# A change to a kernel

A Trainium2 kernel in raw Bass. Each change is traced through the code before it is run; then its result is given, and at the end why.

## The inputs

From the reference program:

~~~python
D_MODEL = 1024
BATCH = 1
SEQ = 256
DEPTH = 2
N_EVEN = (DEPTH + 1) // 2
N_ODD = DEPTH // 2
NORM_EPS = 1e-6
D_FF = 2816
CONV_WIDTH = D_MODEL // 2
CONV_GROUPS = 8
CONV_TAPS = 3
RWKV_WIDTH = D_MODEL - CONV_WIDTH
RWKV_HEAD = 64
RWKV_HEADS = RWKV_WIDTH // RWKV_HEAD
DECAY_RANK = 32
ICLR_RANK = 32
GATE_RANK = 96
RWKV_GN_EPS = 64e-5
RWKV_SHIFT_COLS = 3 * RWKV_WIDTH + DECAY_RANK + ICLR_RANK + GATE_RANK
EVEN_IN = 3 * CONV_WIDTH + RWKV_SHIFT_COLS
_RWKV_SPLITS = (RWKV_WIDTH, 2 * RWKV_WIDTH, 3 * RWKV_WIDTH,
                3 * RWKV_WIDTH + DECAY_RANK, 3 * RWKV_WIDTH + DECAY_RANK + ICLR_RANK)
MLA_HEADS = 8
Q_RANK = 384
KV_RANK = 256
NOPE_DIM = 128
ROPE_DIM = 64
V_DIM = 128
QK_DIM = NOPE_DIM + ROPE_DIM
ODD_IN = Q_RANK + KV_RANK + ROPE_DIM
ROPE_THETA = 10000.0
Q_BLOCK = 128
ATTN_SCALE = QK_DIM ** -0.5
N_MIXERS = 3
REL_BUCKETS = 32
REL_EXACT = REL_BUCKETS // 2
REL_MAX_DIST = 128
ATTN_HEADS = 16
HEAD_DIM = D_MODEL // ATTN_HEADS
CMP_STRIDE = 16
def setup_inputs(seed=0):
    out = dict(first_inputs(seed))
    for name, value in second_inputs(seed + 1).items():
        if name != "x":
            out[name + "_2"] = value
    return out
def setup_inputs(seed=0):
    import zlib
    import numpy as np
    out = dict(_drawn_inputs(seed))
    spreads = {}
    factors = {'rwkv_w_up': 3.251,
     'rwkv_k_k': 5.017,
     'rwkv_k_a': 8.0,
     'rwkv_ln_w': 8.0,
     'rwkv_ln_b': 6.703,
     'mla_q_a_norm': 8.0,
     'mla_kv_a_norm': 8.0,
     'mla_q_norm': 8.0,
     'mla_k_norm': 8.0,
     'nsa_cmp_pos_2': 3.92,
     'hgrn_norm_gain_2': 8.0,
     'hgrn_lb_2': 2.912}
    for name, (base, spread) in spreads.items():
        noise = np.random.default_rng([zlib.crc32(name.encode()), seed]).standard_normal(out[name].shape)
        drawn = base * np.exp(spread * noise) if base else spread * noise
        out[name] = __import__('jax').numpy.asarray(drawn.astype(out[name].dtype))
    for name, factor in factors.items():
        out[name] = (out[name] * factor).astype(out[name].dtype)
    return out
~~~

## The kernel

This version passes the check below. Parts that the changes do not touch are left out, as marked.

~~~python
from contextlib import ExitStack
import math
import numpy as np
import concourse.bass as bass
from concourse import mybir
ALU = mybir.AluOpType
ACT = mybir.ActivationFunctionType
AX = mybir.AxisListType
F32 = mybir.dt.float32
F32R = mybir.dt.float32r
I32 = mybir.dt.int32
U32 = mybir.dt.uint32
P = 128
T = 256
NT = T // P
D = 1024
# ... lines 17 to 19 left out
HALF = 512
# ... lines 21 to 26 left out
def build_program(nc, a, out, stop=None, start=None):
    ctx = ExitStack()
    with ctx:
# ... lines 30 to 40 left out
        xn = sb("xn", [P, NT, D])
        act_hi = sb("act_hi", [P, KC, T], F32R)
        act_lo = sb("act_lo", [P, KC, T], F32R)
        sg = sb("sg", [P, 2, T])
# ... lines 45 to 49 left out
        ident = sb("ident", [P, P])
# ... lines 51 to 59 left out
        level = sb("level", [P, 7, P])
        level0_t = sb("level0_t", [P, P])
        upper = sb("upper", [P, 2, P])
        small = sb("small", [P, 256])
        bank = [ctx.enter_context(nc.psum_tensor(f"bank{i}", [P, HALF], F32)) for i in range(8)]
# ... lines 65 to 76 left out
        pe_done = sem("pe_done")
        act_done = sem("act_done")
        dve_done = sem("dve_done")
        pool_done = sem("pool_done")
# ... lines 81 to 86 left out
        block = ctx.enter_context(nc.Block())
# ... lines 88 to 93 left out
        chain = {"pe": 0, "act": 0, "dve": 0, "pool": 0}
        npt = [0]
        def done(kind, ins):
            chain[kind] += 1
            ins.then_inc(done_of[kind], 1)
            return chain[kind]
        def V(dve, ins):
            dve.wait_ge(dve_done, done("dve", ins))
        def A(act, ins):
            act.wait_ge(act_done, done("act", ins))
        def G(pool, ins):
            pool.wait_ge(pool_done, done("pool", ins))
        def end_phase():
# ... lines 107 to 109 left out
            def _(pe):
                pe.drain().then_inc(phase_done, 1)
                pe.wait_ge(phase_done, n)
            @block.scalar
            def _(act):
                act.drain().then_inc(phase_done, 1)
                act.wait_ge(phase_done, n)
            @block.vector
            def _(dve):
                dve.drain().then_inc(phase_done, 1)
                dve.wait_ge(phase_done, n)
            @block.gpsimd
            def _(pool):
                pool.drain().then_inc(phase_done, 1)
                pool.wait_ge(phase_done, n)
        prime = sb("prime", [P, 1])
        @block.vector
        def _(dve):
            dve.memset(prime[:, :], 0.0).then_inc(a_lo_done, 2)
            dve.memset(neg_half[:, :], -0.5).then_inc(b_lo_done, 2)
        @block.gpsimd
        def _(pool):
            pool.nop().then_inc(a_used, 2)
            pool.nop().then_inc(b_used, 2)
            pool.nop().then_inc(h_done, 2)
            pool.nop().then_inc(pt_read, 2)
# ... lines 136 to 174 left out
        def _(dve):
            dve.memset(tab[32:33, :], -1e30).then_inc(bias_in, 1)
        @block.scalar
        def _(act):
            act.dma_start(tab[0:32, :], a["rel_bias_2"]).then_inc(p_loaded, 16)
            act.dma_start(onehot[:, :], a["c_onehot"]).then_inc(p_loaded, 16)
            act.dma_start(seen[:, :], a["c_seen"]).then_inc(p_loaded, 16)
# ... lines 182 to 185 left out
        def _(pool):
            pool.memset(prow[:, :, :], 0.0).then_inc(prow_zero, 1)
        @block.scalar
        def _(act):
            act.dma_start(ident[:, :], a["c_ident"]).then_inc(p_loaded, 16)
# ... lines 191 to 205 left out
        def _(dve):
            dve.wait_ge(pcol_in, 1)
            dve.tensor_copy(pcol[:, :, :], bank[0][:, 0:3 * P].rearrange("p (a b) -> p a b", a=3)
                            ).then_inc(pcol_done, 1)
        @block.vector
        def _(dve):
            dve.wait_ge(bias_done, 1)
            dve.tensor_scalar(bias_row[:, :], bank[1][0:16, 0:384], 8.0, None, ALU.mult).then_inc(bias_done, 1)
        @block.scalar
        def _(act):
            act.wait_ge(bias_done, 2)
            act.dma_start(bass.AP(scratch, 0, [[P * 512, 16], [513, P], [1, 384]]),
                          bias_row[:, :].unsqueeze(1).to_broadcast((16, P, 384))).then_inc(bias_stored, 16)
        x_loaded = sem("x_loaded")
        @block.sync
        def _(sp):
            sp.dma_start(x[:, :, :], a["x"][0].rearrange("(t p) d -> p t d", p=P)).then_inc(x_loaded, 16)
        @block.scalar
        def _(act):
            act.wait_ge(pcol_done, 1)
            act.wait_ge(x_loaded, 16)
        @block.gpsimd
        def _(pool):
            pool.wait_ge(x_loaded, 16)
# ... lines 230 to 236 left out
        def hi_pair(act, i, s, AW, A0):
# ... lines 238 to 240 left out
            act.activation(hi_a[:, slot, :, :], raw_a[:, slot, :, :], ACT.Copy).then_inc(a_hi_done, 1)
# ... lines 242 to 254 left out
        def _(act):
            hi_pair(act, 0, 0, (0, 0), 0)
        @block.vector
        def _(dve):
            lo_pair(dve, 0, 0, 0)
        def proj_T(source, npairs, dest, evac=None):
# ... lines 261 to 306 left out
            def _(pe):
                def products(i, s):
# ... lines 309 to 341 left out
            def _(act):
                for s in range(npairs):
                    hi_pair(act, 0, s + 1, AW, A0)
            @block.vector
            def _(dve):
                for s in range(npairs):
                    lo_pair(dve, 0, s + 1, A0)
# ... lines 349 to 366 left out
        def split_act(src, k0, n, ready_dve):
            box = []
            @block.scalar
            def _(act):
                act.wait_ge(dve_done, ready_dve)
                box.append(done("act", act.activation(act_hi[:, k0:k0 + n, :], src, ACT.Copy)))
            @block.vector
            def _(dve):
                dve.wait_ge(act_done, box[0])
                dve.tensor_tensor(act_lo[:, k0:k0 + n, :], src, act_hi[:, k0:k0 + n, :].bitcast(F32), ALU.subtract)
        def out_proj(w, scale):
            update_x(a_used, proj_rows(w, KC, D), scale)
        def update_x(used, ready, scale):
            @block.vector
            def _(dve):
                dve.wait_ge(used, ready)
                if x_free[0]:
                    dve.wait_ge(pool_done, x_free[0])
# ... lines 385 to 398 left out
        def pe_transposes(src, nk, waits=()):
# ... lines 400 to 402 left out
            def _(pe):
                for t, ws in enumerate(waits):
# ... lines 405 to 417 left out
            def _(act):
                for k in range(nk):
                    act.wait_ge(xpose_done, base + min(nk, 2 * (k // 2) + 2))
                    act.activation(act_hi[:, dst0 + k, :], view(k), ACT.Copy,
                                   scale=gain(k) if gain else 1.0).then_inc(xhi_done, 1)
# ... lines 423 to 431 left out
        def rms_norm_to_act(layer, which, barrier=False):
# ... lines 433 to 441 left out
            def _(dve):
                for t in range(NT):
                    dve.wait_ge(act_done, sq[t])
                    ms[t] = done("dve", dve.tensor_scalar(ssq[:, t:t + 1], ssq[:, t:t + 1], 1.0 / D, RMS_EPS,
                                                          ALU.mult, ALU.add))
            inverse_root(ms, rs)
            @block.vector
            def _(dve):
                dve.wait_ge(pool_done, rs[0])
                xs[0] = done("dve", dve.tensor_scalar(xn[:, 0, :], x[:, 0, :], rstd[:, 0:1], None, ALU.mult))
            @block.scalar
            def _(act):
                act.wait_ge(pool_done, rs[1])
                xs[1] = done("act", act.activation(xn[:, 1, :], x[:, 1, :], ACT.Copy, scale=rstd[:, 1:2]))
            transpose_split(lambda t, k: xn[:, t, k * P:k * P + P],
                            lambda k: pc("norm", (layer * 3 + which) * KC + k),
                            waits=([(dve_done, xs[0])], [(act_done, xs[1])]), barrier=barrier)
# ... lines 459 to 465 left out
        def layer_norm(layer, which, last=False):
# ... lines 467 to 471 left out
            def _(pool):
                if n > 1:
                    pool.wait_ge(pool_done, free)
# ... lines 475 to 490 left out
            def _(dve):
                for t in range(NT):
                    dve.wait_ge(pool_done, rs[t])
# ... lines 494 to 504 left out
            if last:
                @block.vector
                def _(dve):
                    dve.wait_ge(pool_done, x_free[0])
                    dve.tensor_tensor(x[:, :, :], x[:, :, :], ln_b[:, :].unsqueeze(1).to_broadcast((P, NT, D)), ALU.add)
# ... lines 510 to 522 left out
            def _(dve):
                for k in range(0, KC, 2):
                    two = slice(k, k + 2)
                    dve.wait_ge(act_done, scaled[k + 1])
# ... lines 527 to 531 left out
        def ffn(w_gate, w_up, w_down, scale, last_ffn=False):
# ... lines 533 to 554 left out
            def act_tile(act, i, s):
# ... lines 556 to 558 left out
                act.activation(hi_b[:, slot, :], raw_b[:, slot, :], ACT.Copy).then_inc(b_hi_done, 1)
                act.wait_ge(a_used, i * 2 + (A0 + s + 3))
                act.wait_ge(h_done, i * 2 + (T0 + s + 1))
                act.activation(sg[:, s % 2, :], bank[4 + s % 2][:, 0:T], ACT.Silu).then_inc(silu_done, 1)
# ... lines 563 to 612 left out
            def down(pe, i, s, first=False, last=False):
# ... lines 614 to 616 left out
                for t in range(NT):
                    tok = slice(t * P, t * P + P)
# ... lines 619 to 651 left out
        def conv_rwkv():
# ... lines 653 to 657 left out
            ar = piece(live, 4, 2, 2 * P)
            bt = piece(live + 2048, 4, T)
            kt = piece(live + 3072, 4, T)
            gate = piece(live + 4096, 4, T)
            vtok = piece(live + 5120, 2, HALF)
            bonus = piece(live + 6144, 4, T)
            bktok = piece(live + 7168, 2, HALF)
# ... lines 665 to 701 left out
            def _(act):
                act.wait_ge(dve_done, mixed[0])
                act.activation(dwa[0:32, :], dwa[0:32, :], ACT.Tanh)
                m["tanh"] = done("act", act.activation(dg[0:96, :], dg[0:96, :], ACT.Tanh, scale=0.5))
            @block.vector
            def _(dve):
                dve.wait_ge(act_done, m["tanh"])
                m["dg"] = done("dve", dve.tensor_scalar(dg[0:96, :], dg[0:96, :], 0.5, 0.5, ALU.mult, ALU.add))
# ... lines 710 to 726 left out
            def _(dve):
                half = small[:, 0:8]
                dve.tensor_scalar(half[:, 0:4], pcs("rwkv_w0", 4), 0.5, None, ALU.mult)
                m["half"] = done("dve", dve.tensor_scalar(half[:, 4:8], pcs("rwkv_a0", 4), 0.5, None, ALU.mult))
            ld, aa = tmp[0], tmp[1]
            @block.scalar
            def _(act):
                act.wait_ge(dve_done, m["half"])
                act.wait_ge(pe_done, m["lora"])
                for j, dst in ((0, ld), (1, aa)):
                    for i in range(4):
                        ins = act.activation(dst[:, i, :], bank[2 * j + i // 2][:, (i % 2) * T:(i % 2) * T + T], ACT.Tanh,
                                             bias=small[:, 4 * j + i:4 * j + i + 1], scale=0.5)
                act.activation(gate[:, 0:2, :], bank[6][:, :].rearrange("p (a t) -> p a t", a=2), ACT.Copy)
                act.activation(gate[:, 2:4, :], bank[7][:, :].rearrange("p (a t) -> p a t", a=2), ACT.Copy)
                act.wait_ge(pe_done, m["vtok"])
                act.activation(vtok[:, 0, :], bank[4][:, :], ACT.Copy)
                act.activation(vtok[:, 1, :], bank[5][:, :], ACT.Copy)
            end_phase()
# ... lines 746 to 748 left out
            t5 = xn[:, 1, :].rearrange("p (a t) -> p a t", a=4)
            t6 = xn[:, 0, :].rearrange("p (a t) -> p a t", a=4)
# ... lines 751 to 753 left out
            def _(dve):
                V(dve, dve.tensor_scalar(aa[:, :, :], aa[:, :, :], 0.5, 0.5, ALU.mult, ALU.add))
                V(dve, dve.tensor_scalar(ld[:, :, :], ld[:, :, :], 1.0, -0.5 * E05, ALU.add, ALU.mult))
# ... lines 757 to 760 left out
                for n in range(7):
                    dst = (sumA, sumB)[n % 2]
                    w = 1 << n
                    V(dve, dve.tensor_tensor(chunks(dst)[:, :, w:P], chunks(src)[:, :, w:P], chunks(src)[:, :, 0:P - w], ALU.add))
                    V(dve, dve.tensor_copy(chunks(dst)[:, :, 0:w], chunks(src)[:, :, 0:w]))
                    src = dst
                V(dve, dve.tensor_scalar(kh[:, :, :], aa[:, :, :], -1.0, None, ALU.add))
                for i in range(4):
                    V(dve, dve.tensor_scalar(kh[:, i, :], kh[:, i, :], pc("rwkv_k_a", i), 1.0, ALU.mult, ALU.add))
# ... lines 770 to 772 left out
                m["rkr"] = chain["dve"]
# ... lines 774 to 783 left out
            def from_banks(b):
                return [(bank[b + i][:, :].rearrange("p (a t) -> p a t", a=2), slice(2 * i, 2 * i + 2)) for i in range(2)]
            @block.vector
            def _(dve):
                dve.wait_ge(pe_done, m["kksum"])
                for src, at in from_banks(0):
                    last = done("dve", dve.tensor_scalar(t5[:, at, :], src, 1e-24, None, ALU.max))
                m["kkmax"] = last
            @block.scalar
            def _(act):
                act.wait_ge(dve_done, m["kkmax"])
                m["kknorm"] = done("act", act.activation(t5, t5, ACT.Sqrt))
            L = sumA
            cmid = chunks(L)[:, :, P // 2 - 1]
            cend = chunks(L)[:, :, P - 1]
            lab = t6
            @block.vector
            def _(dve):
                V(dve, dve.tensor_copy(small[:, 8:16], cmid))
                V(dve, dve.tensor_tensor(small[:, 16:24], cend, small[:, 8:16], ALU.subtract))
                V(dve, dve.tensor_tensor(sumB.rearrange("p a (c t) -> p (a c) t", c=2), chunks(L),
                                         small[:, 8:16].unsqueeze(2).to_broadcast((P, 8, P)), ALU.subtract))
                s2 = small[:, 16:24].rearrange("p (a c) -> p a c", c=2)[:, :, 0]
                s1 = small[:, 8:16].rearrange("p (a c) -> p a c", c=2)[:, :, 1]
                V(dve, dve.tensor_tensor(small[:, 24:28], s2, s1, ALU.add))
                m["logs"] = done("dve", dve.tensor_tensor(lab, sumB[:, :, :], ld[:, :, :], ALU.subtract))
                dve.wait_ge(act_done, m["kknorm"])
                V(dve, dve.reciprocal(t5, t5))
                V(dve, dve.tensor_tensor(kk[:, :, :], kk[:, :, :], t5, ALU.mult))
                dve.wait_ge(pe_done, m["rkrsum"])
                for src, at in from_banks(2):
                    V(dve, dve.tensor_tensor(bonus[:, at, :], src, v[:, at, :], ALU.mult))
            @block.scalar
            def _(act):
                act.wait_ge(dve_done, m["logs"])
                act.activation(small[:, 28:32], small[:, 24:28], ACT.Exp)
                for c in range(2):
                    tok = slice(c * P, c * P + P)
                    act.activation(ar[:, :, c, 0:P], lab[:, :, tok], ACT.Exp)
                    act.activation(ar[:, :, c, P:2 * P], sumB[:, :, tok], ACT.Exp)
                m["exps"] = done("act", act.activation(bt[:, :, :], sumB[:, :, :], ACT.Exp, scale=-1.0))
            @block.vector
            def _(dve):
                dve.wait_ge(act_done, m["exps"])
                V(dve, dve.tensor_tensor(kt[:, :, :], bt[:, :, :], kh[:, :, :], ALU.mult))
                V(dve, dve.tensor_tensor(bt[:, :, :], bt[:, :, :], kk[:, :, :], ALU.mult))
                V(dve, dve.tensor_tensor(bt[:, :, :], bt[:, :, :], aa[:, :, :], ALU.mult))
                for c in range(2):
                    tok = slice(c * P, c * P + P)
# ... lines 833 to 850 stand in the diff
                    for i in range(4):
                        ins = pe.transpose(bank[6 + j][:, i * P:i * P + P], src[:, i, 0:P], ident[:, :])
                m["bkt"] = done("pe", ins)
            @block.scalar
            def _(act):
# ... lines 856 to 1005 stand in the diff
            def _(pe):
                for i in range(2):
                    ins = pe.matmul(bank[i][:, :], block_ones[:, :], flat(yT[:, 2 * i:2 * i + 2, :]), start=True, stop=True)
                m["mu"] = done("pe", ins)
            @block.vector
            def _(dve):
                dve.wait_ge(pe_done, m["mu"])
                for src, at in from_banks(0):
                    V(dve, dve.scalar_tensor_tensor(yT[:, at, :], src, -1.0 / 64, yT[:, at, :], ALU.mult, ALU.add))
                m["sq"] = done("dve", dve.tensor_tensor(sq[:, :, :], yT, yT, ALU.mult))
            @block.tensor
            def _(pe):
                pe.wait_ge(dve_done, m["sq"])
                for i in range(2):
                    ins = pe.matmul(bank[2 + i][:, :], block_ones[:, :], flat(sq[:, 2 * i:2 * i + 2, :]), start=True, stop=True)
                m["var"] = done("pe", ins)
            @block.vector
            def _(dve):
                dve.wait_ge(pe_done, m["var"])
                for src, at in from_banks(2):
                    m["ve"] = done("dve", dve.tensor_scalar(rs[:, at, :], src, 1.0 / 64, 64e-5, ALU.mult, ALU.add))
            @block.scalar
            def _(act):
                act.wait_ge(dve_done, m["ve"])
                m["sd"] = done("act", act.activation(rs[:, :, :], rs[:, :, :], ACT.Sqrt))
            @block.vector
            def _(dve):
                dve.wait_ge(act_done, m["sd"])
                V(dve, dve.reciprocal(rs[:, :, :], rs[:, :, :]))
                V(dve, dve.tensor_tensor(yT, yT, rs[:, :, :], ALU.mult))
                for i in range(4):
                    V(dve, dve.tensor_scalar(yT[:, i, :], yT[:, i, :], pc("rwkv_ln_w", i), pc("rwkv_ln_b", i), ALU.mult, ALU.add))
                V(dve, dve.tensor_tensor(yT, yT, bonus[:, :, :], ALU.add))
                m["yg"] = done("dve", dve.tensor_tensor(yT, yT, gate[:, :, :], ALU.mult))
            split_act(yT, 4, 4, m["yg"])
            end_phase()
            out_proj(a["even_w_out"][0], 1.0)
        def mla():
            H, NOPE, ROPE, QR, KVR = 8, 128, 64, 384, 256
            QK = NOPE + ROPE
            m = {}
            qn = piece(0, NT, H, NOPE)
# ... lines 1048 to 1058 left out
            mask = piece(17280, 3 * P)
# ... lines 1060 to 1062 left out
            work = xn[:, :, :]
            misc_loaded = sem("mla_loaded")
            @block.gpsimd
            def _(pool):
                G(pool, pool.memset(mask, 0.0))
                for c in (0, 2):
                    v = mask[:, c * P:c * P + P]
                    ins = pool.affine_select(out=v, in_=v, compare_op=ALU.is_ge, fill=-1e30, base=0,
                                             pattern=[[-1, P]], channel_multiplier=1)
                m["mask"] = done("pool", ins)
            pos_i = small[:, 0:2].bitcast(I32)
# ... lines 1074 to 1078 left out
            def _(pool):
                for i, n in enumerate(("mla_q_norm", "mla_k_norm")):
                    pool.dma_start(rope_g[:, i, :], a[n][0:1, NOPE:QK].to_broadcast((P, ROPE))).then_inc(misc_loaded, 16)
                pool.dma_start(freq, a["c_inv_freq"].to_broadcast((P, 32))).then_inc(misc_loaded, 16)
# ... lines 1083 to 1085 left out
            def _(dve):
                dve.wait_ge(misc_loaded, 64)
                V(dve, dve.tensor_copy(small[:, 2:4], pos_i))
                for t in range(NT):
                    V(dve, dve.tensor_scalar(ang[:, t * 32:t * 32 + 32], freq, small[:, 2 + t:3 + t], None, ALU.mult))
                V(dve, dve.tensor_scalar(turns, ang, 1.0 / (2 * math.pi), None, ALU.mult))
                V(dve, dve.tensor_scalar(turns, turns, 12582912.0, None, ALU.add))
                V(dve, dve.tensor_scalar(turns, turns, -12582912.0, None, ALU.add))
# ... lines 1094 to 1096 left out
                for c in (c1, c2, c3):
                    V(dve, dve.scalar_tensor_tensor(ang, turns, -c, ang, ALU.mult, ALU.add))
# ... lines 1099 to 1101 left out
                m["arg"] = done("dve", dve.tensor_scalar(arg[:, 0:64], ang, math.pi / 2, None, ALU.add))
            @block.scalar
            def _(act):
                act.wait_ge(dve_done, m["arg"])
                act.activation(cs[:, :, :, :], arg.rearrange("p (a b c) -> p a b c", a=2, b=2), ACT.Sin)
            ready = proj_rows(a["odd_w_in"][0], KC, 704)
            @block.scalar
            def _(act):
# ... lines 1110 to 1113 left out
                act.wait_ge(act_done, m["cp"])
# ... lines 1115 to 1119 left out
            def _(dve):
                dve.wait_ge(act_done, m["ss"])
                dve.tensor_scalar(small[:, 0:2], small[:, 0:2], 1.0 / QR, RMS_EPS, ALU.mult, ALU.add)
                m["ms"] = done("dve", dve.tensor_scalar(small[:, 2:4], small[:, 2:4], 1.0 / KVR, RMS_EPS, ALU.mult, ALU.add))
            @block.gpsimd
            def _(pool):
                pool.wait_ge(dve_done, m["ms"])
                m["rs"] = done("pool", pool.tensor_tensor(out=small[:, 4:8], in0=small[:, 0:4], in1=neg_half[:, 0:4], op=ALU.pow))
            @block.vector
            def _(dve):
                dve.wait_ge(pool_done, m["rs"])
# ... lines 1131 to 1137 left out
            for g in range(2):
# ... lines 1139 to 1147 left out
                def _(dve):
                    dve.wait_ge(act_done, m["qs"])
# ... lines 1150 to 1190 left out
            def _(dve):
                dve.wait_ge(pool_done, m["hr"])
# ... lines 1193 to 1224 left out
            pe0, act0 = chain["pe"], chain["act"]
            @block.tensor
            def _(pe):
                for n, (src, dst, gain) in enumerate(jobs):
                    if n >= 4:
                        pe.wait_ge(act_done, act0 + n - 3)
# ... lines 1231 to 1235 left out
            def _(act):
                for n, (src, dst, gain) in enumerate(jobs):
                    act.wait_ge(pe_done, pe0 + n + 1)
# ... lines 1239 to 1243 left out
            def scores(h):
                @block.tensor
                def _(pe):
# ... lines 1247 to 1249 left out
                    for cols, t, n in parts:
                        tok = slice(t * P, t * P + P)
# ... lines 1252 to 1255 left out
                def _(dve):
                    if h == 0:
                        dve.wait_ge(pool_done, m["mask"])
                    dve.wait_ge(pe_done, m["s", h])
                    if h >= 2:
                        dve.wait_ge(pe_done, m["t", h - 2])
# ... lines 1262 to 1277 left out
                def _(dve):
                    dve.wait_ge(act_done, m["e", h])
# ... lines 1280 to 1284 left out
            def turn(h):
                @block.tensor
                def _(pe):
                    pe.wait_ge(dve_done, m["p", h])
                    if h >= 2:
                        pe.wait_ge(act_done, m["pt", h - 2])
# ... lines 1291 to 1294 left out
                def _(act):
                    act.wait_ge(pe_done, m["t", h])
                    if h >= 2:
                        act.wait_ge(pe_done, m["o", h - 2])
                    m["pt", h] = done("act", act.activation(prT[:, h % 2, :], bank[2 + h % 2][:, 0:3 * P], ACT.Copy))
            def values(h):
                @block.tensor
                def _(pe):
                    pe.wait_ge(act_done, m["pt", h])
# ... lines 1304 to 1309 left out
                def _(act):
                    act.wait_ge(pe_done, m["o", h])
                    m["hi", h] = done("act", act.activation(act_hi[:, h, :], bank[4 + h % 2][:, 0:T], ACT.Copy))
                @block.vector
                def _(dve):
                    dve.wait_ge(act_done, m["hi", h])
                    m["lo", h] = done("dve", dve.tensor_tensor(act_lo[:, h, :], bank[4 + h % 2][:, 0:T],
                                                               act_hi[:, h, :].bitcast(F32), ALU.subtract))
# ... lines 1318 to 1338 left out
        def nsa():
# ... lines 1340 to 1369 left out
            def _(dve):
                dve.wait_ge(act_done, m["g"])
                dve.tensor_scalar(gates[:, :, :], gates[:, :, :], 0.5, 0.5, ALU.mult, ALU.add)
# ... lines 1373 to 1401 left out
            def _(act):
                act.wait_ge(pe_done, m["hid"])
# ... lines 1404 to 1408 left out
            def _(pe):
                pe.wait_ge(act_done, m["gelu"])
# ... lines 1411 to 1417 left out
            def _(act):
                act.wait_ge(pe_done, m["kc"])
                act.activation(kcd[:, :], bank[3][:, 0:G4 * NCMP], ACT.Copy)
                act.activation(vc[0:NCMP, :], bank[4][0:NCMP, 0:T], ACT.Copy)
# ... lines 1422 to 1434 left out
            def scores(h):
# ... lines 1436 to 1451 left out
                def _(dve):
                    dve.wait_ge(pe_done, m["s", h])
                    if h >= 2:
                        dve.wait_ge(pe_done, m["t", h - 2])
# ... lines 1456 to 1468 left out
                def _(dve):
                    dve.wait_ge(act_done, m["e", h])
# ... lines 1471 to 1476 left out
            def turn(h):
                @block.tensor
                def _(pe):
                    pe.wait_ge(dve_done, m["p", h])
                    if h >= 1:
                        pe.wait_ge(act_done, m["pt", h - 1])
# ... lines 1483 to 1489 left out
                def _(act):
                    act.wait_ge(pe_done, m["t", h])
                    if h >= 2:
                        act.wait_ge(pe_done, m["o", h - 2])
# ... lines 1494 to 1496 left out
                    act.wait_ge(act_done, m["pt", h])
            def values(h):
# ... lines 1499 to 1501 left out
                def _(pe):
                    pe.wait_ge(act_done, m["pt", h])
# ... lines 1504 to 1513 left out
                def _(act):
                    act.wait_ge(pe_done, m["o", h])
                    m["hi", h] = done("act", act.activation(act_hi[q, h // 2, :], bank[6 + h % 2][q, 0:T], ACT.Copy))
                @block.vector
                def _(dve):
                    dve.wait_ge(act_done, m["hi", h])
                    m["lo", h] = done("dve", dve.tensor_tensor(act_lo[q, h // 2, :], bank[6 + h % 2][q, 0:T],
                                                               act_hi[q, h // 2, :].bitcast(F32), ALU.subtract))
# ... lines 1522 to 1531 left out
        def hgrn():
# ... lines 1533 to 1547 left out
            def _(pool):
                pool.memset(ones, 1.0)
                m["zero"] = done("pool", pool.memset(at[:, :, :, :], 0.0))
            @block.vector
            def _(dve):
                t0, r0 = col_of["lb"]
                m["d"] = done("dve", dve.tensor_tensor(small[:, 16:24], pcol[:, t0, r0 + 8:r0 + 16], pcol[:, t0, r0:r0 + 8], ALU.subtract))
            @block.scalar
            def _(act):
                act.wait_ge(dve_done, m["d"])
                act.activation(lbc, small[:, 16:24], ACT.Sigmoid)
                act.activation(lbn, small[:, 16:24], ACT.Sigmoid, scale=-1.0)
# ... lines 1560 to 1583 left out
            for l in range(9):
                seg = 1 << max(l - 1, 0)
                @block.tensor
                def _(pe):
                    for g in range(2):
# ... lines 1589 to 1592 left out
                        for j in range(4):
                            h = 4 * g + j
                            if l < 8:
                                for t in range(NT):
                                    tok = slice(t * P, t * P + P)
# ... lines 1598 to 1602 left out
                def _(dve):
                    if l == 0:
                        dve.wait_ge(dve_done, m["fk"])
                        dve.wait_ge(pool_done, m["zero"])
                    for g in range(2):
                        dve.wait_ge(pe_done, m["a", l, g])
# ... lines 1609 to 1622 left out
                        mask = ident[:, :] if l == 0 else level[:, min(l - 1, 6), :]
# ... lines 1624 to 1642 left out
            def _(act):
                for i in range(4):
                    act.wait_ge(pe_done, m["o", i])
# ... lines 1646 to 1649 left out
            def _(pe):
                for i in range(4):
                    pe.wait_ge(act_done, m["sq", i])
# ... lines 1653 to 1655 left out
            def _(dve):
                for i in range(4):
                    dve.wait_ge(pe_done, m["ms", i])
# ... lines 1659 to 1661 left out
            def _(act):
                act.wait_ge(dve_done, m["ve"])
                m["sd"] = done("act", act.activation(rs[:, :, :], rs[:, :, :], ACT.Sqrt))
            @block.vector
            def _(dve):
                dve.wait_ge(act_done, m["sd"])
# ... lines 1668 to 1719 left out
        def _(sp):
            sp.wait_ge(phase_done, 4 * nphase[0])
            sp.dma_start(out[0].rearrange("(t p) d -> p t d", p=P), x[:, :, :]).then_inc(out_stored, 16)
            sp.wait_ge(out_stored, 16)
            sp.wait_ge(bias_stored, 16)
def constants():
# ... lines 1726 to 1730 left out
    level = np.stack([(i[:, None] >> (l + 1) == i[None, :] >> (l + 1)) & ((i[:, None] >> l) % 2 == 0)
# ... lines 1732 to 1757 left out
~~~

## The check

Each version is built for the chip and then run in the instruction-level simulator with its race detector on. The run must end, and the outputs must be finite and agree with the reference within bounds. A version can fail by a data race, a semaphore race, a deadlock, NaN or inf, wrong values, a read of memory that it has not written, or a refusal by the build. The simulator fills memory that was never written with NaN and refuses most reads of bytes that still belong to an earlier tile.

## Change 1, to the kernel above

~~~diff
--- before.py
+++ after.py
@@ -833,18 +833,179 @@
                     V(dve, dve.scalar_tensor_tensor(ar[:, :, c, 0:P], ar[:, :, c, 0:P], -1.0, kk[:, :, tok], ALU.mult, ALU.mult))
                     V(dve, dve.tensor_tensor(ar[:, :, c, P:2 * P], ar[:, :, c, P:2 * P], r[:, :, tok], ALU.mult))
             end_phase()
-            mm = piece(0, 8, 4, P)
-            X = piece(4096, 8, P)
-            XT = piece(5120, 8, P)
-            ct = piece(6144, 8, P)
-            ysb = piece(7168, 8, P)
-            zs = piece(8192, HALF)
-            us = piece(8704, HALF)
-            s0 = piece(9216, 4, 64)
+            XT = piece(0, 4, 4, P)
+            abT = piece(2048, 4, 4, P)
+            X = piece(4096, 4, 4, P)
+            ct = piece(6144, 4, 4, P)
+            ysb = piece(8192, 4, 4, P)
+            mm = piece(2048, 2, 8, 3, P)
+            zs = xn[:, 0, 0:HALF]
+            us = xn[:, 0, HALF:D]
+            s0 = sg[:, :, :].rearrange("p a b -> p (a b)")[:, 0:256].rearrange("p (i d) -> p i d", i=4)
             yT = t5
+            heads = [(slice(64 * e, 64 * e + 64), i, slice((2 * i + e) * 64, (2 * i + e) * 64 + 64))
+                     for e in range(2) for i in range(4)]
+            tiles = [slice(c * P, c * P + P) for c in range(2)]
+            def four(b, n=4):
+                return bank[b][:, 0:n * P].rearrange("p (a b) -> p a b", a=n)
+            def over_heads(mask):
+                return mask.bitcast(U32).unsqueeze(1).to_broadcast((P, 4, P))
+            eye4 = ident[:, :].unsqueeze(1).to_broadcast((P, 4, P))
             @block.gpsimd
             def _(pool):
-                m["zero"] = done("pool", pool.memset(piece(0, 4096), 0.0))
+                m["zero"] = done("pool", pool.memset(abT[:, :, :, :], 0.0))
+                for g in range(4):
+                    m["eye", g] = done("pool", pool.tensor_copy(X[:, g, :, :], eye4))
+            @block.scalar
+            def _(act):
+                for g in range(4):
+                    m["eyeT", g] = done("act", act.activation(XT[:, g, :, :], eye4, ACT.Copy))
+            @block.tensor
+            def _(pe):
+                for g in range(4):
+                    c = g // 2
+                    for e in range(4 * (g % 2), 4 * (g % 2) + 4):
+                        q, i, hv = heads[e]
+                        pe.matmul(bank[2 * g][:, i * P:i * P + P], bt[q, i, tiles[c]], ar[q, i, c, 0:P], start=True, stop=True)
+                        ins = pe.matmul(bank[2 * g + 1][:, i * P:i * P + P], ar[q, i, c, 0:P], bt[q, i, tiles[c]],
+                                        start=True, stop=True)
+                    m["ab", g] = done("pe", ins)
+            @block.vector
+            def _(dve):
+                dve.wait_ge(pool_done, m["zero"])
+                for g in range(4):
+                    dve.wait_ge(pe_done, m["ab", g])
+                    m["abT", g] = done("dve", dve.copy_predicated(abT[:, g, :, :], over_heads(upper[:, 0, :]), four(2 * g)))
+                    dve.wait_ge(pool_done, m["eye", g])
+                    dve.copy_predicated(X[:, g, :, :], over_heads(level0_t[:, :]), four(2 * g + 1))
+                    dve.wait_ge(act_done, m["eyeT", g])
+                    m["x", g] = done("dve", dve.copy_predicated(XT[:, g, :, :], over_heads(level[:, 0, :]), four(2 * g)))
+            for l in range(1, 7):
+                @block.gpsimd
+                def _(pool):
+                    for g in range(4):
+                        if l == 1:
+                            pool.wait_ge(dve_done, m["abT", g])
+                        else:
+                            pool.wait_ge(pe_done, m["y", g])
+                        m["c", g] = done("pool", pool.tensor_tensor(
+                            out=ct[:, g, :, :], in0=abT[:, g, :, :],
+                            in1=level[:, l, :].unsqueeze(1).to_broadcast((P, 4, P)), op=ALU.mult))
+                @block.tensor
+                def _(pe):
+                    for g in range(4):
+                        pe.wait_ge(pool_done, m["c", g])
+                        pe.wait_ge(dve_done, m["x", g])
+                        for h in range(4):
+                            ins = pe.matmul(bank[2 * g][:, h * P:h * P + P], ct[:, g, h, :], X[:, g, h, :], start=True, stop=True)
+                        m["y", g] = done("pe", ins)
+                @block.scalar
+                def _(act):
+                    for g in range(4):
+                        act.wait_ge(pe_done, m["y", g])
+                        m["ys", g] = done("act", act.activation(ysb[:, g, :, :], four(2 * g), ACT.Copy))
+                @block.tensor
+                def _(pe):
+                    for g in range(4):
+                        pe.wait_ge(act_done, m["ys", g])
+                        for h in range(4):
+                            if l < 6:
+                                pe.matmul(bank[2 * g][:, h * P:h * P + P], XT[:, g, h, :], ysb[:, g, h, :], start=True, stop=True)
+                            ins = pe.matmul(bank[2 * g + 1][:, h * P:h * P + P], ysb[:, g, h, :], XT[:, g, h, :], start=True, stop=True)
+                        m["dx", g] = done("pe", ins)
+                @block.vector
+                def _(dve):
+                    for g in range(4):
+                        dve.wait_ge(pe_done, m["dx", g])
+                        if l < 6:
+                            done("dve", dve.tensor_tensor(X[:, g, :, :], four(2 * g), X[:, g, :, :], ALU.add))
+                        m["x", g] = done("dve", dve.tensor_tensor(XT[:, g, :, :], four(2 * g + 1), XT[:, g, :, :], ALU.add))
+            @block.gpsimd
+            def _(pool):
+                for c in range(2):
+                    pool.wait_ge(pe_done, m["y", 3])
+                    m["zero", c] = done("pool", pool.memset(mm[:, c, :, :, :], 0.0))
+            def products(c):
+                @block.tensor
+                def _(pe):
+                    for e, (q, i, hv) in enumerate(heads):
+                        if c == 0 and e == 0:
+                            pe.wait_ge(dve_done, m["x", 3])
+                        if c or e >= 4:
+                            pe.wait_ge(dve_done, m["mm", (8 * c + e - 4) // 8, (e + 4) % 8])
+                        pe.matmul(bank[e % 4][:, 0:2 * P], kt[q, i, tiles[c]], ar[q, i, c, :], start=True, stop=True)
+                        m["p", c, e] = done("pe", pe.matmul(bank[e % 4][:, 2 * P:3 * P], bt[q, i, tiles[c]], ar[q, i, c, P:2 * P],
+                                                            start=True, stop=True))
+                        m["mm", c, e] = chain["dve"] + e + 1
+                @block.vector
+                def _(dve):
+                    dve.wait_ge(pool_done, m["zero", c])
+                    for e in range(8):
+                        dve.wait_ge(pe_done, m["p", c, e])
+                        dve.copy_predicated(mm[:, c, e, 0:2, :], upper[:, :, :].bitcast(U32),
+                                            bank[e % 4][:, 0:2 * P].rearrange("p (a b) -> p a b", a=2))
+                        n = done("dve", dve.copy_predicated(mm[:, c, e, 2, :], upper[:, 1, :].bitcast(U32), bank[e % 4][:, 2 * P:3 * P]))
+                        assert n == m["mm", c, e]
+            def solve(c, zb):
+                @block.tensor
+                def _(pe):
+                    pe.wait_ge(dve_done, m["mm", c, 7])
+                    if c == 1:
+                        pe.wait_ge(dve_done, m["s0"])
+                    for e, (q, i, hv) in enumerate(heads):
+                        o = bank[zb[e // 4]][:, i * 64:i * 64 + 64]
+                        ins = pe.matmul(o, mm[:, c, e, 0, :], vtok[:, c, hv], start=True, stop=(c == 0))
+                        if c == 1:
+                            ins = pe.matmul(o, ar[q, i, c, 0:P], s0[q, i, :], start=False, stop=True)
+                    m["z"] = done("pe", ins)
+                @block.scalar
+                def _(act):
+                    act.wait_ge(pe_done, m["z"])
+                    act.activation(zs[:, 0:256], bank[zb[0]][:, 0:256], ACT.Copy)
+                    m["zs"] = done("act", act.activation(zs[:, 256:512], bank[zb[1]][:, 0:256], ACT.Copy))
+            def apply(c, ub, yb, sb_):
+                @block.tensor
+                def _(pe):
+                    pe.wait_ge(act_done, m["zs"])
+                    for e in range(8):
+                        ins = pe.matmul(bank[ub][:, e * 64:e * 64 + 64], XT[:, 2 * c + e // 4, e % 4, :], zs[:, e * 64:e * 64 + 64],
+                                        start=True, stop=True)
+                    m["u"] = done("pe", ins)
+                @block.scalar
+                def _(act):
+                    act.wait_ge(pe_done, m["u"])
+                    m["us"] = done("act", act.activation(us, bank[ub][:, :], ACT.Copy))
+                @block.tensor
+                def _(pe):
+                    pe.wait_ge(act_done, m["us"])
+                    if c == 0:
+                        pe.wait_ge(act_done, m["bktok"])
+                        for e, (q, i, hv) in enumerate(heads):
+                            o = bank[sb_[e // 4]][q, i * 64:i * 64 + 64]
+                            pe.matmul(o, bktok[:, 0, hv], us[:, e * 64:e * 64 + 64], start=True, stop=False)
+                            ins = pe.matmul(o, bktok[:, 1, hv], vtok[:, c, hv], start=False, stop=True)
+                        m["s"] = done("pe", ins)
+                    for e, (q, i, hv) in enumerate(heads):
+                        o = bank[yb[e // 4]][q, i * P:i * P + P]
+                        pe.matmul(o, us[:, e * 64:e * 64 + 64], mm[:, c, e, 2, :], start=True, stop=False)
+                        ins = pe.matmul(o, vtok[:, c, hv], mm[:, c, e, 1, :], start=False, stop=(c == 0))
+                        if c == 1:
+                            ins = pe.matmul(o, s0[q, i, :], ar[q, i, c, P:2 * P], start=False, stop=True)
+                    m["y"] = done("pe", ins)
+                @block.vector
+                def _(dve):
+                    if c == 0:
+                        dve.wait_ge(pe_done, m["s"])
+                        for i in range(4):
+                            for e in range(2):
+                                q = slice(64 * e, 64 * e + 64)
+                                m["s0"] = done("dve", dve.tensor_scalar(s0[q, i, :], bank[sb_[e]][q, i * 64:i * 64 + 64],
+                                                                        small[q, 28 + i:29 + i], None, ALU.mult))
+                    dve.wait_ge(pe_done, m["y"])
+                    for e in range(2):
+                        q = slice(64 * e, 64 * e + 64)
+                        dve.tensor_copy(yT[q, :, tiles[c]], four(yb[e])[q, :, :])
+            products(0)
             @block.tensor
             def _(pe):
                 for j, src in ((0, bt), (1, kt)):
@@ -856,150 +1017,12 @@
                 act.wait_ge(pe_done, m["bkt"])
                 act.activation(bktok[:, 0, :], bank[6][:, :], ACT.Copy)
                 m["bktok"] = done("act", act.activation(bktok[:, 1, :], bank[7][:, :], ACT.Copy))
-            heads = [(slice(64 * e, 64 * e + 64), i, slice((2 * i + e) * 64, (2 * i + e) * 64 + 64))
-                     for e in range(2) for i in range(4)]
-            for c in range(2):
-                tok = slice(c * P, c * P + P)
-                start = chain["dve"]
-                @block.tensor
-                def _(pe):
-                    for e, (q, i, hv) in enumerate(heads):
-                        if e >= 4:
-                            pe.wait_ge(dve_done, start + e - 3)
-                        pe.matmul(bank[e % 4][:, 0:2 * P], bt[q, i, tok], ar[q, i, c, :], start=True, stop=True)
-                        done("pe", pe.matmul(bank[e % 4][:, 2 * P:4 * P], kt[q, i, tok], ar[q, i, c, :], start=True, stop=True))
-                    for e, (q, i, hv) in enumerate(heads):
-                        ins = pe.matmul(bank[4 + e // 4][:, i * P:i * P + P], ar[q, i, c, 0:P], bt[q, i, tok],
-                                        start=True, stop=True)
-                    done("pe", ins)
-                pe0 = chain["pe"] - 9
-                @block.gpsimd
-                def _(pool):
-                    for h in range(8):
-                        pool.tensor_copy(X[:, h, :], ident[:, :])
-                        ins = pool.tensor_copy(XT[:, h, :], ident[:, :])
-                    m["eye"] = done("pool", ins)
-                @block.vector
-                def _(dve):
-                    dve.wait_ge(pool_done, m["zero"])
-                    mask = upper[:, :, :].bitcast(U32)
-                    for h in range(8):
-                        dve.wait_ge(pe_done, pe0 + h + 1)
-                        for f in range(2):
-                            ins = dve.copy_predicated(mm[:, h, 2 * f:2 * f + 2, :], mask, bank[h % 4][:, 2 * f * P:2 * f * P + 2 * P]
-                                                      .rearrange("p (a b) -> p a b", a=2))
-                        done("dve", ins)
-                    m["mm"] = chain["dve"]
-                    dve.wait_ge(pool_done, m["eye"])
-                    dve.wait_ge(pe_done, pe0 + 9)
-                    dve.wait_ge(dve_done, m["mm"])
-                    for q in range(2):
-                        g = slice(4 * q, 4 * q + 4)
-                        done("dve", dve.copy_predicated(X[:, g, :], level0_t[:, :].bitcast(U32).unsqueeze(1).to_broadcast((P, 4, P)),
-                                            bank[4 + q][:, :].rearrange("p (a b) -> p a b", a=4)))
-                        m["x", q] = done("dve", dve.copy_predicated(XT[:, g, :], level[:, 0, :].bitcast(U32).unsqueeze(1).to_broadcast((P, 4, P)),
-                                            mm[:, g, 0, :]))
-                for l in range(1, 7):
-                    @block.gpsimd
-                    def _(pool):
-                        for q in range(2):
-                            g = slice(4 * q, 4 * q + 4)
-                            if l == 1:
-                                pool.wait_ge(dve_done, m["mm"])
-                            else:
-                                pool.wait_ge(pe_done, m["y", q])
-                            m["c", q] = done("pool", pool.tensor_tensor(
-                                out=ct[:, g, :], in0=mm[:, g, 0, :],
-                                in1=level[:, l, :].unsqueeze(1).to_broadcast((P, 4, P)), op=ALU.mult))
-                    @block.tensor
-                    def _(pe):
-                        for q in range(2):
-                            pe.wait_ge(pool_done, m["c", q])
-                            pe.wait_ge(dve_done, m["x", q])
-                            for h in range(4):
-                                ins = pe.matmul(bank[q][:, h * P:h * P + P], ct[:, 4 * q + h, :], X[:, 4 * q + h, :],
-                                                start=True, stop=True)
-                            m["y", q] = done("pe", ins)
-                    @block.scalar
-                    def _(act):
-                        for q in range(2):
-                            act.wait_ge(pe_done, m["y", q])
-                            m["ys", q] = done("act", act.activation(
-                                ysb[:, 4 * q:4 * q + 4, :], bank[q][:, :].rearrange("p (a b) -> p a b", a=4), ACT.Copy))
-                    @block.tensor
-                    def _(pe):
-                        for q in range(2):
-                            pe.wait_ge(act_done, m["ys", q])
-                            for h in range(4):
-                                e = 4 * q + h
-                                if l < 6:
-                                    pe.matmul(bank[2 + q][:, h * P:h * P + P], XT[:, e, :], ysb[:, e, :], start=True, stop=True)
-                                ins = pe.matmul(bank[4 + q][:, h * P:h * P + P], ysb[:, e, :], XT[:, e, :], start=True, stop=True)
-                            m["dx", q] = done("pe", ins)
-                    @block.vector
-                    def _(dve):
-                        for q in range(2):
-                            g = slice(4 * q, 4 * q + 4)
-                            dve.wait_ge(pe_done, m["dx", q])
-                            if l < 6:
-                                done("dve", dve.tensor_tensor(X[:, g, :], bank[2 + q][:, :].rearrange("p (a b) -> p a b", a=4),
-                                                              X[:, g, :], ALU.add))
-                            m["x", q] = done("dve", dve.tensor_tensor(
-                                XT[:, g, :], bank[4 + q][:, :].rearrange("p (a b) -> p a b", a=4), XT[:, g, :], ALU.add))
-                @block.tensor
-                def _(pe):
-                    for e, (q, i, hv) in enumerate(heads):
-                        o = bank[6 * (e // 4)][:, i * 64:i * 64 + 64]
-                        ins = pe.matmul(o, mm[:, e, 2, :], vtok[:, c, hv], start=True, stop=(c == 0))
-                        if c == 1:
-                            ins = pe.matmul(o, ar[q, i, c, 0:P], s0[q, i, :], start=False, stop=True)
-                    m["z"] = done("pe", ins)
-                @block.scalar
-                def _(act):
-                    act.wait_ge(pe_done, m["z"])
-                    act.activation(zs[:, 0:256], bank[0][:, 0:256], ACT.Copy)
-                    m["zs"] = done("act", act.activation(zs[:, 256:512], bank[6][:, 0:256], ACT.Copy))
-                @block.tensor
-                def _(pe):
-                    pe.wait_ge(act_done, m["zs"])
-                    pe.wait_ge(dve_done, m["x", 1])
-                    for e in range(8):
-                        ins = pe.matmul(bank[1][:, e * 64:e * 64 + 64], XT[:, e, :], zs[:, e * 64:e * 64 + 64], start=True, stop=True)
-                    m["u"] = done("pe", ins)
-                @block.scalar
-                def _(act):
-                    act.wait_ge(pe_done, m["u"])
-                    m["us"] = done("act", act.activation(us[:, :], bank[1][:, :], ACT.Copy))
-                @block.tensor
-                def _(pe):
-                    pe.wait_ge(act_done, m["us"])
-                    for e, (q, i, hv) in enumerate(heads):
-                        o = bank[2 + e // 4][q, i * P:i * P + P]
-                        ue = us[:, e * 64:e * 64 + 64]
-                        pe.matmul(o, ue, mm[:, e, 1, :], start=True, stop=False)
-                        ins = pe.matmul(o, vtok[:, c, hv], mm[:, e, 3, :], start=False, stop=(c == 0))
-                        if c == 1:
-                            ins = pe.matmul(o, s0[q, i, :], ar[q, i, c, P:2 * P], start=False, stop=True)
-                    m["y"] = done("pe", ins)
-                    if c == 0:
-                        for e, (q, i, hv) in enumerate(heads):
-                            o = bank[4 + e // 4][q, i * 64:i * 64 + 64]
-                            pe.matmul(o, bktok[:, 0, hv], us[:, e * 64:e * 64 + 64], start=True, stop=False)
-                            ins = pe.matmul(o, bktok[:, 1, hv], vtok[:, c, hv], start=False, stop=True)
-                        m["s"] = done("pe", ins)
-                @block.vector
-                def _(dve):
-                    dve.wait_ge(pe_done, m["y"])
-                    for e in range(2):
-                        q = slice(64 * e, 64 * e + 64)
-                        dve.tensor_copy(yT[q, :, tok], bank[2 + e][q, :].rearrange("p (a b) -> p a b", a=4))
-                    if c == 0:
-                        dve.wait_ge(pe_done, m["s"])
-                        for i in range(4):
-                            for e in range(2):
-                                q = slice(64 * e, 64 * e + 64)
-                                dve.tensor_scalar(s0[q, i, :], bank[4 + e][q, i * 64:i * 64 + 64], small[q, 28 + i:29 + i], None, ALU.mult)
-                end_phase()
+            solve(0, (4, 5))
+            products(1)
+            apply(0, 6, (7, 4), (5, 3))
+            solve(1, (0, 1))
+            apply(1, 2, (5, 6), None)
+            end_phase()
             sq = piece(0, 4, T)
             rs = piece(1024, 4, T)
             @block.tensor
~~~

### Trace

1. The diff, hunk by hunk.
   - Arena: `XT` at 0, `abT` 2048, `X` 4096, `ct` 6144, `ysb` 8192 to 10240. `mm` becomes `piece(2048, 2, 8, 3, P)`. `zs` and `us` move to `xn[:, 0]`, `s0` to `sg`.
   - Pool clears `abT` and copies identity to `X`; ACT copies identity to `XT`.
   - PE makes a·b products for four groups g (c = g // 2, half of the heads), banks 2g and 2g+1; DVE masks them.
   - Levels 1 to 6 run on four groups in those banks.
   - Pool clears `mm`. `products(c)` uses banks 0 to 3, `solve(c, zb)` forms z, `apply` forms u, state and y.
   - The call order is products(0), the kept bkt transposes, solve(0, (4, 5)), products(1), apply(0, 6, (7, 4), (5, 3)), solve(1, (0, 1)), apply(1, 2, (5, 6), None). The `end_phase()` inside the c loop goes; one remains at the end.

2. Space. `mm` holds 2·8·3·128 = 6144 floats, so 2048 to 8192. `ysb` now ends at 10240, where the old pieces ended at 9472. The line that sets `live` is left out, so whether `ar` starts above 10240 cannot be shown from the printed lines.

3. New names. `xn[:, 0]` was `lab` (`t6`), last read by the `ar` exponentials before `end_phase()`. `yT = t5` is `xn[:, 1]`, which is disjoint. `s0` uses 256 of the 512 floats of `sg`; `sg` is shown in use only by `ffn`. `s0` is written by DVE under `m["s0"]`, and `solve(1)` waits for that. These moves hold on the printed lines.

4. Start-up. DVE waits for `m["zero"]`, `m["ab", g]`, `m["eye", g]` and `m["eyeT", g]` before touching `abT`, `X`, `XT`. Group 0 uses heads 0 to 3 on partitions 0 to 63 into banks 0 and 1; group 1 uses heads 4 to 7 on partitions 64 to 127 into banks 2 and 3. No bank receives two row tiles here. Pool touches only SBUF; PSUM sources belong to DVE and ACT.

5. Levels, l = 1, g = 0. Does y overwrite bank 0 while DVE still reads it? `pe.wait_ge(dve_done, m["x", g])` names the `XT` copy, the last of three DVE reads, so no. ACT copies bank 0 to `ysb`; dx waits `m["ys", g]` before rewriting bank 0. DVE adds after `m["dx", g]`. At l = 2 and l = 6 the same x wait protects banks 0 and 1, and pool rewrites `ct` after the previous `m["y", g]`. `ysb` is rewritten only after the new y, which follows x, which follows the dx that read it. The cycle is ordered at all trips.

6. Clearing `mm` over `abT`, `X`, `ct`. Pool waits for `m["y", 3]` of l = 6. That is the last read of `X` and `ct`, and it follows pool's own last read of `abT`. DVE skips `X` at l = 6 by `if l < 6`, so nothing writes `X` afterwards. Closed.

7. Values. Slot 0:2 holds kt·a and kt·r, slot 2 holds bt·r. `solve` uses slot 0 with `vtok`; `apply` uses `us` with slot 2 and `vtok` with slot 1. This matches the old slots 2, 1 and 3. The `XT` index `2 * c + e // 4, e % 4` matches the group and head order.

8. `products(0)`. `m["x", 3]` frees all eight banks. Heads 4 to 7 wait for `m["mm", 0, 0]` to `m["mm", 0, 3]`. The predicted number `chain["dve"] + e + 1` agrees with DVE, which counts once per e, so the assert holds. The bkt transposes then use banks 6 and 7, free since that same x wait; ACT reads them under `m["bkt"]`.

9. `solve(0, (4, 5))` waits for `m["mm", 0, 7]` and writes banks 4 and 5; ACT reads both for `zs`. Then `products(1)`: e = 0 waits (8 + 0 − 4) // 8 = 0, index 4, so `m["mm", 0, 4]`, the last reader of bank 0. e = 7 waits (8 + 7 − 4) // 8 = 1, index 11 % 8 = 3, so `m["mm", 1, 3]`, and writes bank 3. DVE then reads bank 3 into `mm[:, 1, 7]`, ending in `m["mm", 1, 7]`.

10. `apply(0, 6, (7, 4), (5, 3))`, bank by bank. Bank 6: its reader is the bktok copy, earlier on ACT's strict FIFO than `zs`; PE waits `m["zs"]`. Bank 5 and bank 4: read for `zs`, covered. Bank 7: covered by `m["bktok"]`. Bank 3: `o = bank[sb_[e // 4]][q, i * 64:i * 64 + 64]` for e = 4 to 7 writes bank 3, partitions 64 to 127, columns 0 to 255.

11. What orders that write after DVE's read of bank 3 for c = 1, e = 7? PE's waits after `products(1)` are `m["zs"]`, `m["us"]` and `m["bktok"]`, all on `act_done`. `zs` depends on `m["z"]`, issued by PE before `products(1)`. `us` depends on `m["u"]`, and u reads `XT` and `zs` only. `bktok` depends on the transposes, also earlier. None passes through `m["mm", 1, 4]` to `m["mm", 1, 7]`. The latest DVE count PE has seen is `m["mm", 1, 3]`.

12. Does another route close it? DVE waits for `m["s"]` only after its mm copies, which orders DVE against PE, not PE against DVE. `solve(1)` waits `m["mm", 1, 7]`, but it comes after apply(0) on the PE queue. The two DVE copies of e = 7 read columns 0 to 383 on all partitions, so they overlap the state products in bytes as well as in bank and quadrants. After PE issues head 7, DVE may still owe up to four heads of copies, while PE proceeds through u, one ACT copy and four state heads. The Trainium skill's PSUM page says a TensorE write and a VectorE access to one bank and quadrant must be guarded by a semaphore; hardware raises a collision and does not arbitrate. No guard exists here.

13. The remainder, briefly. `solve(1, (0, 1))` waits `m["mm", 1, 7]` and `m["s0"]`; bank 2 in apply(1) is thereby free, bank 5 by `m["s0"]`, bank 6 by `us`. `zs` and `us` are rewritten only after PE's reads, through `m["z"]` and `m["u"]`. Waits all point backwards in issue order, so no cycle appears.

14. Weighing. One fault stands out: state products into bank 3 are unordered with DVE's read of the last c = 1 products. It is a missing order on every schedule; wrong values would need PE to write bank 3 before DVE has finished reading it. The unseen `live` is a lesser doubt. The forecast is a data race on bank 3.

Verdict before the run: it fails with a data race (chance of passing: 6 in 100).

### Result

The version failed with a data race.

~~~text
PsumBankConflict: PSUM bank conflict (core 0): PE WRITE(bank3) and the earlier DVE READ(bank3) both use PSUM bank 3, partitions 64-95, and nothing orders them: the earlier instruction is DVE instruction #325 and engine PE is only synchronized with DVE instructions through #317.
Prior Instruction I-2164 : DVE CopyPredicated out=[dt.float32@arena_set+8064:[[18484, 128], [1, 128]]] in=[dt.uint32@upper_set+128:[[256, 128], [1, 128]], dt.float32@bank3_set+256:[[512, 128], [1, 128]]]  update:S[dve_done]++1
Current Instruction I-2192 :  PE Matmult out=[dt.float32@bank3_set+32768:[[512, 64], [1, 64]]] in=[dt.float32@xn_set+768:[[2048, 128], [1, 64]], dt.float32@arena_set+17524:[[18484, 128], [1, 64]]] start_tensor_calc=True stop_tensor_calc=False tile_size=(128, 64) tile_position=(0, 64) 
~~~

## Trying a fix

Steps 11 and 12 found it: DVE #325 is the c = 1, e = 7 copy from bank 3, and PE knows only #317, `m["mm", 1, 3]`. PE must wait for `m["mm", 1, 7]` before the state products; the other bank reuses are guarded.

~~~diff
--- before.py
+++ after.py
@@ -981,4 +981,5 @@
                     if c == 0:
                         pe.wait_ge(act_done, m["bktok"])
+                        pe.wait_ge(dve_done, m["mm", 1, 7])
                         for e, (q, i, hv) in enumerate(heads):
                             o = bank[sb_[e // 4]][q, i * 64:i * 64 + 64]
~~~

The wait puts every c = 1 copy, including both bank 3 reads of head 7, before the first state product. The key exists because `products(1)` is called before `apply(0)`, and those copies need only earlier PE products and pool clears, so no cycle arises. The message's operand 17524 gives `live` = 17524 - 7168 - 64 - 128·0 - 0 = 10292, above 10240, so space fits. A later hidden fault is the small remaining risk. Chance of passing: 92 in 100.

The patched version passed the check.

The run confirms that the added wait closes the conflict and that the check finds no second fault behind it; the patched version was not run on a chip. The patch cures the fault and keeps the change's bank plan. It gives up one overlap: the state products of heads 0 to 3 write bank 5, yet now also wait for head 7's copies. The same wait placed before head 4 would also cover bank 3.

## Why change 1 failed

The deciding rule comes from the Trainium skill's PSUM page: accesses by two engines to one bank and 32-partition quadrant need a semaphore between them, whatever the columns. Before the change, the state products wrote banks 4 and 5, and PE had already waited for `m["x", 1]` after DVE's last reads of them; an `end_phase()` then closed each c. By the same page, an actual overlap on a chip raises `PSUM_COLLISION` and spoils reads; whether timing would produce it there was not run.

The trace in hindsight. The forecast was right. Steps 10 and 11 decided it: they found the write to bank 3 and traced every PE wait after `products(1)` to `act_done`.

Step 13's "Waits all point backwards in issue order" is too wide for the whole change: in `products(c)` heads 4 to 7 wait for `m["mm", c, 0]` to `m["mm", c, 3]`, DVE copies that the code issues only after that PE block, which is why their counts are predicted. There is still no cycle, because those copies wait only for earlier work, the last of it `m["p", c, 0]` to `m["p", c, 3]`, which PE issues before those waits.

Step 2 left `live` open, and the forecast of the try settled it from the message. Step 3 leaned on printed uses of `sg` only; the patched version, which keeps those moves and passed, supports it.

To carry over. When phases are interleaved and a PSUM bank is reassigned, list the other engine's last access to that bank in the quadrants to be written, and find what orders the new write after it: a wait on the writing queue for at least that access's count, or for work that itself follows that access. A wait for the next-to-last batch, or for another engine's work that does not follow that access, does not do it.
